# A change to a kernel

A Trainium2 kernel in raw Bass. Each change is traced through the code before it is run; then its result is given, and at the end why.

## The inputs

From the reference program:

~~~python
D_MODEL = 1024
BATCH = 1
SEQ = 256
DEPTH = 2
GRID_W = 64
CTX_LEN = 256
NA_HEADS = 8
NA_HEAD_DIM = 64
NA_WIN_ROWS = 8
NA_WIN_COLS = 16
NA_RPB_ROWS = 2 * NA_WIN_ROWS - 1
NA_RPB_COLS = 2 * NA_WIN_COLS - 1
GQA_HEADS = 8
GQA_KV_HEADS = 2
GQA_HEAD_DIM = 64
Q_BLOCK = 128
ROPE_THETA = 10000.0
HY_WIDTH = 512
HY_SHORT = 3
HY_FILTER_BANDS = 8
HY_FILTER_EMB = 1 + 2 * HY_FILTER_BANDS
HY_FILTER_HIDDEN = 64
HY_FAST_DECAY = 0.3
HY_SLOW_DECAY = 1.5
HY_DECAY_TARGET = 1e-2
PEER_HEADS = 8
PEER_NKEYS = 128
PEER_EXPERTS = PEER_NKEYS * PEER_NKEYS
PEER_DKEY = 256
PEER_TOPK = 16
PEER_CHUNK = 128
N_BRANCHES = 3
NA_WIDTH = NA_HEADS * NA_HEAD_DIM
GQA_Q_WIDTH = GQA_HEADS * GQA_HEAD_DIM
GQA_KV_WIDTH = GQA_KV_HEADS * GQA_HEAD_DIM
IN_SPLITS = (NA_WIDTH, NA_WIDTH, NA_WIDTH, GQA_Q_WIDTH, GQA_KV_WIDTH, GQA_KV_WIDTH, 3 * HY_WIDTH, N_BRANCHES * D_MODEL)
IN_COLS = sum(IN_SPLITS)
ALPHA = (2 * DEPTH) ** 0.25
BETA = (8 * DEPTH) ** -0.25
LN_EPS = 1e-5
RMS_EPS = 1e-6
~~~

The reference program's inputs, by name, type and shape:

~~~text
x: float32 [1, 256, 1024]
c: float32 [1, 1024]
ctx: float32 [1, 256, 1024]
c_ctx: float32 [1024]
w_ada: float32 [2, 1024, 6144]
b_ada: float32 [2, 6144]
w_in: float32 [2, 1024, 6912]
na_rpb: float32 [2, 8, 15, 31]
gqa_q_gain: float32 [2, 64]
gqa_k_gain: float32 [2, 64]
hy_short_w: float32 [2, 3, 1536]
hy_short_b: float32 [2, 1536]
hy_f_w1: float32 [2, 17, 64]
hy_f_b1: float32 [2, 64]
hy_f_freq1: float32 [2, 64]
hy_f_w2: float32 [2, 64, 64]
hy_f_b2: float32 [2, 64]
hy_f_freq2: float32 [2, 64]
hy_f_w3: float32 [2, 64, 1024]
hy_f_b3: float32 [2, 1024]
hy_bias: float32 [2, 512]
w_br_a: float32 [2, 512, 1024]
w_br_b: float32 [2, 512, 1024]
w_br_c: float32 [2, 512, 1024]
w_out: float32 [2, 1024, 1024]
ln1_g: float32 [2, 1024]
ln1_b: float32 [2, 1024]
peer_w_q: float32 [2, 1024, 2048]
peer_sub_keys: float32 [2, 2, 128, 128]
peer_u: float32 [2, 16384, 1024]
peer_v: float32 [2, 16384, 1024]
ln2_g: float32 [2, 1024]
ln2_b: float32 [2, 1024]
~~~

## The kernel

This version passes the check below. Parts that the changes do not touch are left out, as marked.

~~~python
import math
from contextlib import ExitStack
import numpy as np
import concourse.bass as bass
from concourse import mybir
f32 = mybir.dt.float32
u32 = mybir.dt.uint32
ALU = mybir.AluOpType
ACT = mybir.ActivationFunctionType
AX = mybir.AxisListType
P = 128
D = 1024
KT = D // P
DEPTH = 2
TX = 256
NT = 2 * TX // P
GRID_W = 64
ROWS = TX // GRID_W
HEADS, DH = 8, 64
KVH = 2
HY = 512
CT = HY // P
FREQ_TILES = 4
EMB, HID = 17, 64
RPB_R, RPB_C = 15, 31
PEER_H, NKEYS, TOPK = 8, 128, 16
HP = 2 * PEER_H
SLOTS = PEER_H * TOPK
EXPERTS = NKEYS * NKEYS
IN_COLS = 6912
ALPHA = (2 * DEPTH) ** 0.25
LN_EPS, RMS_EPS = 1e-5, 1e-6
SCALE = DH ** -0.5
BC = 512
MASKED = -1.0e30
LOWEST = -3.0e38
TWO_PI = 2.0 * math.pi
PI_A = 6.28125
PI_B = float(np.float32(np.round((TWO_PI - PI_A) * 2 ** 22) / 2 ** 22))
PI_C = TWO_PI - PI_A - PI_B
ROUNDER = 1.5 * 2.0 ** 23
PI_IN = 3.1415925
NB = 8
QA, KA, VA_, QB, KVB, X0, X1, XV, GATES = 0, 512, 1024, 1536, 2048, 2304, 2816, 3328, 3840
class Steps:
    def __init__(self, eng, sem):
        self.eng, self.sem, self.n = eng, sem, 0
    def __call__(self, ins):
        self.n += 1
        ins.then_inc(self.sem, 1)
        self.eng.wait_ge(self.sem, self.n)
def program(nc, a, scratch, out):
    ctx = ExitStack()
    with ctx:
        def sb(name, shape, dt=f32):
            return ctx.enter_context(nc.sbuf_tensor(name, shape, dt))
        def sem(name):
            return ctx.enter_context(nc.semaphore(name))
        arena = sb("arena", [P, 200 * 256])
        def at(kib, *dims, dt=None):
            n = int(np.prod(dims))
            o = int(kib * 256)
            assert o + n <= 200 * 256
            v = arena[:, o:o + n]
            if dt is not None:
                v = v.bitcast(dt)
            if len(dims) > 1:
                names = "abcde"[:len(dims)]
                v = v.rearrange(f"p ({' '.join(names)}) -> p {' '.join(names)}", **dict(zip(names, dims)))
            return v
        ps = ctx.enter_context(nc.psum_tensor("ps", [P, 8, 512], f32))
# ... lines 72 to 81 left out
        S = dict(nc=nc, a=a, scratch=scratch, out=out, sb=sb, sem=sem, at=at, ps=ps, x=x, ident=ident,
# ... lines 83 to 87 left out
            def _(pool):
                pool.memset(ident[:], 0.0).then_inc(setup_done, 1)
                pool.memset(ones[:], 1.0).then_inc(setup_done, 1)
                pool.memset(eps_ln[:], LN_EPS).then_inc(setup_done, 1)
                pool.memset(ones_but_first[:], 1.0).then_inc(setup_done, 1)
                pool.wait_ge(setup_done, 4)
                pool.memset(ones_but_first[0:1, :], 0.0).then_inc(setup_done, 1)
                pool.affine_select(out=ident[:], in_=ident[:], compare_op=ALU.not_equal, fill=1.0, base=0,
                                   pattern=[[-1, P]], channel_multiplier=1).then_inc(setup_done, 1)
                pool.wait_ge(setup_done, 6)
            @block.sync
            def _(sp):
                sp.dma_start(x[:, 0:2, :], a["x"][0].rearrange("(t p) d -> p t d", p=P)).then_inc(consts_loaded, 16)
                sp.dma_start(x[:, 2:4, :], a["ctx"][0].rearrange("(t p) d -> p t d", p=P)).then_inc(consts_loaded, 16)
                sp.dma_start(rope_cos[:], a["k_cos"]).then_inc(consts_loaded, 16)
                sp.dma_start(rope_sin[:], a["k_sin"]).then_inc(consts_loaded, 16)
                sp.dma_start(iota16[:], a["k_iota"]).then_inc(consts_loaded, 16)
                sp.wait_ge(consts_loaded, 80)
        for l in range(DEPTH):
            for stage in (modulation_and_filter, mixer, peer):
                own, sems = ExitStack(), []
                def stage_sem(name):
                    sems.append(nc.alloc_semaphore(name=name))
                    return sems[-1]
                with own:
                    stage(l, {**S, "sem": stage_sem, "own": own})
# ... lines 114 to 116 left out
def modulation_and_filter(l, S):
    nc, a, at, ps = S["nc"], S["a"], S["at"], S["ps"]
    def sem(name):
        return S["sem"](f"{name}_f{l}")
    NBLK = 6 * D // BC
    ring = at(32, 2, KT, BC)
    ksp = at(64, 6, HY)
    F = at(76, 4, 6, P)
    G = at(88, FREQ_TILES, TX)
# ... lines 126 to 151 left out
    SPECTRA = (0, 1, 3, 4, 5)
    N_LOADS = 14
    with nc.Block() as block:
        @block.sync
        def _(sp):
            for b in range(NBLK):
                if b >= 2:
                    sp.wait_ge(block_used, b - 1)
                sp.dma_start(ring[:, b % 2], a["w_ada"][l].rearrange("(p t) n -> p t n", t=KT)[:, :, b * BC:(b + 1) * BC]
                             ).then_inc(block_in[b % 2], 16)
            sp.wait_ge(ada_added, NBLK)
            sp.dma_start(S["scratch"]["mod"][l], brow[0:2, :]).then_inc(mod_stored, 16)
            sp.wait_ge(mod_stored, 16)
        @block.gpsimd
        def _(pool):
            pool.memset(hid[HID:HID + 1, 5, :], 1.0).then_inc(ones_row, 1)
            col = lambda name: a[name][l].rearrange("(h o) -> h o", o=1)
            for dst, src in ((cin[:, 0, :], a["c"][0].rearrange("(p t) -> p t", t=KT)),
                             (cin[:, 1, :], a["c_ctx"].rearrange("(p t) -> p t", t=KT)),
                             (zT[0:EMB, :], a["k_z"]), (w1[0:EMB, :], a["hy_f_w1"][l]), (w2[0:HID, :], a["hy_f_w2"][l]),
                             (vecs[0:HID, 0:1], col("hy_f_b1")), (vecs[0:HID, 1:2], col("hy_f_freq1")),
                             (vecs[0:HID, 2:3], col("hy_f_b2")), (vecs[0:HID, 3:4], col("hy_f_freq2")),
                             (w3[0:HID, :], a["hy_f_w3"][l]), (w3[HID:HID + 1, :], a["hy_f_b3"][l:l + 1, :]),
                             (dec, a["k_decay"]), (F, a["k_fwd"]),
                             (brow[0:2, :], a["b_ada"][l].partition_broadcast(2))):
                pool.dma_start(dst, src).then_inc(loaded, 16)
        @block.scalar
        def _(act):
            act.dma_start(G, a["k_inv"]).then_inc(inverse_in, 16)
            act.wait_ge(loaded, 16 * N_LOADS)
            act.activation(csig, cin, ACT.Sigmoid).then_inc(sig_ready, 1)
            for i in range(2):
                act.wait_ge(arg_ready, i + 1)
                act.activation(hid[0:HID, 4 + i], hid[0:HID, 0], ACT.Sin).then_inc(sin_ready, 1)
            for i in range(4):
                act.wait_ge(k_ready, i + 1)
                if i:
                    act.wait_ge(abs_used, i)
                act.activation(kabs, kk[:, i], ACT.Abs).then_inc(abs_ready, 1)
            act.wait_ge(inverse_in, 16)
        @block.vector
        def _(dve):
            step = Steps(dve, dve_step)
            dve.wait_ge(sig_ready, 1)
            dve.tensor_tensor(csilu, cin, csig, ALU.mult).then_inc(silu_ready, 1)
            arg, turns = hid[0:HID, 0], hid[0:HID, 1]
            def add_bias(b):
                part = b * BC // D
                dve.wait_ge(ada_ready, b + 1)
                dve.scalar_tensor_tensor(out=brow[0:2, b * BC:(b + 1) * BC], in0=ps[0:2, b % 2, :],
                                         scalar=1.0 if part in (1, 4) else 0.0, in1=brow[0:2, b * BC:(b + 1) * BC],
                                         op0=ALU.add, op1=ALU.add).then_inc(ada_added, 1)
            dve.wait_ge(loaded, 16 * N_LOADS)
            for i in range(2):
                dve.wait_ge(hidden_ps, i + 1)
                if i:
                    dve.wait_ge(sin_ready, i)
                step(dve.tensor_scalar(arg, ps[0:HID, 7, 0:TX], vecs[0:HID, 2 * i:2 * i + 1],
                                       vecs[0:HID, 2 * i + 1:2 * i + 2], ALU.add, ALU.mult))
                step(dve.tensor_scalar(turns, arg, 1.0 / TWO_PI, ROUNDER, ALU.mult, ALU.add))
                step(dve.tensor_scalar(turns, turns, ROUNDER, None, ALU.subtract))
                for part in (PI_A, PI_B, PI_C):
                    step(dve.scalar_tensor_tensor(out=arg, in0=turns, scalar=-part, in1=arg, op0=ALU.mult, op1=ALU.add))
                dve.tensor_scalar(arg, arg, PI_IN, -PI_IN, ALU.min, ALU.max).then_inc(arg_ready, 1)
                add_bias(i)
            for i in range(4):
                dve.wait_ge(k_ps, i + 1)
                dve.tensor_tensor(kk[:, i], ps[:, 2 + i, :], dec[:, i // 2], ALU.mult).then_inc(k_ready, 1)
            add_bias(2)
            dve.wait_ge(norm_ready, 1)
            step(dve.reciprocal(rnorm, ps[:, 6, :]))
            for n, m in enumerate(SPECTRA):
                dve.wait_ge(spec_ps, n + 1)
                dve.tensor_tensor(ksp[:, m], ps[:, 2 + n % 4, :], rnorm, ALU.mult).then_inc(spec_ready, 1)
            for b in range(3, NBLK):
                add_bias(b)
        @block.tensor
        def _(pe):
            def ada(b):
                pe.wait_ge(block_in[b % 2], 16 * (b // 2 + 1))
                if b >= 2:
                    pe.wait_ge(ada_added, b - 1)
                for k in range(KT):
                    last = pe.matmul(ps[0:2, b % 2, :], csilu[:, :, k], ring[:, b % 2, k, :],
                                     start=(k == 0), stop=(k == KT - 1))
                last.then_inc(ada_ready, 1)
                pe.wait_ge(ada_ready, b + 1)
                pe.sem_inc(block_used, 1)
            pe.wait_ge(loaded, 16 * N_LOADS)
            pe.matmul(ps[0:HID, 7, 0:TX], w1[0:EMB, :], zT[0:EMB, :], start=True, stop=True).then_inc(hidden_ps, 1)
            pe.wait_ge(silu_ready, 1)
            ada(0)
            pe.wait_ge(sin_ready, 1)
            pe.matmul(ps[0:HID, 7, 0:TX], w2[0:HID, :], hid[0:HID, 4, :], start=True, stop=True).then_inc(hidden_ps, 1)
            ada(1)
            pe.wait_ge(sin_ready, 2)
            pe.wait_ge(ones_row, 1)
            for i in range(4):
                t, half = i // 2, i % 2
                pe.matmul(ps[:, 2 + i, :], hid[0:HID + 1, 5, t * P:(t + 1) * P], w3[0:HID + 1, half * HY:(half + 1) * HY],
                          start=True, stop=True).then_inc(k_ps, 1)
            ada(2)
            for i in range(4):
                pe.wait_ge(abs_ready, i + 1)
                w = S["ones_but_first"] if i == 1 else S["ones"]
                ins = pe.matmul(ps[:, 6, :], w[:], kabs, start=(i == 0), stop=(i == 3))
                ins.then_inc(abs_used, 1)
            pe.wait_ge(abs_used, 4)
            pe.sem_inc(norm_ready, 1)
            pe.wait_ge(k_ready, 4)
            for n, m in enumerate(SPECTRA):
                if n >= 4:
                    pe.wait_ge(spec_ready, n - 3)
                for i in range(4):
                    last = pe.matmul(ps[:, 2 + n % 4, :], F[:, i, m, :], kk[:, i], start=(i == 0), stop=(i == 3))
                last.then_inc(spec_ps, 1)
            for b in range(3, NBLK):
                ada(b)
def layer_norm_tail(dve, act_sqrt, step, r, stats, mv, sd, gain, shift, dst):
    step(dve.bn_stats(stats[:, 0, :], r[:, 0:512]))
    step(dve.bn_stats(stats[:, 1, :], r[:, 512:1024]))
    dve_ins = dve.bn_aggr(mv, stats.rearrange("p a b -> p (a b)"))
    act_sqrt(dve_ins)
    step(dve.reciprocal(sd, sd))
    step(dve.tensor_scalar(r, r, mv[:, 0:1], sd, ALU.subtract, ALU.mult))
    step(dve.tensor_tensor(r, r, gain, ALU.mult))
    return dve.tensor_tensor(dst, r, shift, ALU.add)
def mixer(l, S):
    nc, a, at, ps, x, ident = S["nc"], S["a"], S["at"], S["ps"], S["x"], S["ident"]
    def sem(name):
        return S["sem"](f"{name}_m{l}")
    need_ctx = l < DEPTH - 1
    NS = 2 if need_ctx else 1
    NQ = NS * TX
    NQT = NQ // P
# ... lines 287 to 289 left out
    F = at(76, 4, 6, P)
    G = at(88, FREQ_TILES, TX)
# ... lines 292 to 318 left out
    resid = at(76, 2, D)
    sbn = lambda n, shape: S["own"].enter_context(nc.sbuf_tensor(f"{n}_m{l}", shape, f32))
# ... lines 321 to 331 left out
    N_IN = 14
# ... lines 333 to 335 left out
    N_SMALL = 4 + 4 + 1 + 2 + 1
# ... lines 337 to 357 left out
    N_CONV = 12
    def first_of(kind):
        return next(j for j, job in enumerate(jobs) if job[0] == kind)
    units = [(br, s, h) for br in "ab" for s in range(NS) for h in range(HEADS)]
    NV = 2 * len(units)
    def gt_index(t, part):
        return 2 * t + part if t < NQT else 2 * NQT + (t - NQT)
    def keys_of(s):
        return (0, 4) if s == 0 else (2, 2)
    T_LAG, E_LAG, O_LAG = 3, 3, 5
    with nc.Block() as block:
        @block.sync
        def _(sp):
            for i, (c0, w) in enumerate(zip(blocks, widths)):
                if i >= 2:
                    sp.wait_ge(block_used, i - 1)
                src = (a["w_in"][l].rearrange("(p k) n -> p k n", k=KT) if i < N_IN else
                       a["w_out"][l].rearrange("(k p) n -> p k n", p=P))
                sp.dma_start(ring[:, i % 2, :, 0:w], src[:, :, c0:c0 + w]
                             ).then_inc(block_in[i % 2], 16)
        @block.gpsimd
        def _(pool):
            mod = S["scratch"]["mod"][l]
            for i, part in enumerate((1, 0)):
                for s in range(2):
                    pool.dma_start(modc[:, i, s, :], mod[s, part * D:(part + 1) * D].rearrange("(p k) -> p k", k=KT)
                                   ).then_inc(small_in, 16)
            for j in range(3):
                pool.dma_start(convw[:, j, :], a["hy_short_w"][l, j].rearrange("(c p) -> p c", p=P),
                               allow_slow_non_contiguous=True).then_inc(small_in, 16)
            pool.dma_start(convw[:, 3, :], a["hy_short_b"][l].rearrange("(c p) -> p c", p=P),
                           allow_slow_non_contiguous=True).then_inc(small_in, 16)
            pool.dma_start(hyb[:], a["hy_bias"][l].rearrange("(c p) -> p c", p=P),
                           allow_slow_non_contiguous=True).then_inc(small_in, 16)
            pool.dma_start(gains[:, 0, :], a["gqa_q_gain"][l].partition_broadcast(P)).then_inc(small_in, 16)
            pool.dma_start(gains[:, 1, :], a["gqa_k_gain"][l].partition_broadcast(P)).then_inc(small_in, 16)
            pool.dma_start(mask[:], a["k_mask"]).then_inc(small_in, 16)
            n = HEADS * RPB_R
            pool.memset(pad[:], 0.0).then_inc(pad_cleared, 1)
            pool.wait_ge(pad_cleared, 1)
            pool.dma_start(pad[0:n, GRID_W - 16:GRID_W - 16 + RPB_C], a["na_rpb"][l].rearrange("h r c -> (h r) c")
                           ).then_inc(rpb_step, 16)
            pool.wait_ge(rpb_step, 16)
            sc = S["scratch"]["rpb"][l]
            padv = pad[0:n, 0:1]
            shifted = bass.AP(padv.tensor, padv.offset + GRID_W - 1, [list(padv.ap[0]), [-1, GRID_W], [1, GRID_W]])
            pool.dma_start(sc, shifted).then_inc(rpb_step, 16)
            pool.wait_ge(rpb_step, 32)
            for h in range(HEADS):
                for r in range(ROWS):
                    half, row = r % 2, h * RPB_R + 7 - r
                    pool.dma_start(bias[64 * half:64 * half + 64, h, r // 2, :].rearrange("p (a b) -> p a b", a=ROWS),
                                   sc[row:row + ROWS].rearrange("a p b -> p a b")).then_inc(bias_in, 16)
            pool.wait_ge(o_ready, len(units))
            brs = [a[n][l].rearrange("(k p) n -> p k n", p=P) for n in ("w_br_a", "w_br_b", "w_br_c")]
            pool.dma_start(wbr[0], brs[0]).then_inc(br_in[0], 16)
            pool.dma_start(wbr[1], brs[1]).then_inc(br_in[1], 16)
            for s in range(NS):
                pool.dma_start(g1[:, s, :], mod[s, 2 * D:3 * D].partition_broadcast(P)).then_inc(vec_in, 16)
            pool.dma_start(ln_g, a["ln1_g"][l].partition_broadcast(P)).then_inc(vec_in, 16)
            pool.dma_start(ln_b, a["ln1_b"][l].partition_broadcast(P)).then_inc(vec_in, 16)
            pool.wait_ge(br_ps, KT)
            pool.dma_start(wbr[0], brs[2]).then_inc(br_in[0], 16)
# ... lines 421 to 502 left out
        def _(dve):
# ... lines 504 to 543 left out
            dve.scalar_tensor_tensor(out=b3, in0=b3, scalar=1.0 / SCALE,
                                     in1=mask[:].unsqueeze(1).broadcast_to([P, HEADS * 2 * ROWS, GRID_W]),
                                     op0=ALU.mult, op1=ALU.add).then_inc(bias_ready, 1)
            for t in range(NT):
                h0 = 0 if t < NQT else 8
# ... lines 549 to 551 left out
                if h0:
                    step(dve.memset(ms[:, t, 0:8], 1.0))
            dve.tensor_scalar(ms[:], ms[:], 1.0 / DH, RMS_EPS, ALU.mult, ALU.add).then_inc(ms_ready, 1)
            dve.wait_ge(root_ready, 1)
            step(dve.reciprocal(rs[:], rs[:]))
# ... lines 557 to 600 left out
            for n in range(3 * KT):
# ... lines 602 to 606 left out
                else:
                    step(dve.tensor_tensor(sg[:, n % 2, :], sg[:, n % 2, :], ps[:, 2 + n % 2, 0:NQ], ALU.mult))
                    dve.tensor_tensor(mT[:, j, :], mT[:, j, :], sg[:, n % 2, :], ALU.add).then_inc(merged, 1)
            dve.wait_ge(vec_in, 16 * (NS + 2))
            for t in range(NQT):
# ... lines 612 to 618 left out
                def root(ins):
                    ins.then_inc(var_ready, 1)
                    dve.wait_ge(sd_ready, t + 1)
# ... lines 622 to 624 left out
        def _(pe):
# ... lines 626 to 632 left out
            def arrived(i):
                pe.wait_ge(block_in[i % 2], 16 * (i // 2 + 1))
            def done_with(ins, sem_, n):
                ins.then_inc(sem_, 1)
                pe.wait_ge(sem_, n)
                pe.sem_inc(block_used, 1)
            def job(j):
# ... lines 640 to 669 left out
            def u_spectrum(s):
                pe.wait_ge(un_ready, 2 * s + 2)
                if s >= 1:
                    pe.wait_ge(yspec_ready, s)
                for m in range(FREQ_TILES):
                    for t in range(2):
                        last = pe.matmul(ps[:, 2 + m, :], F[:, 2 * t, m, :], un[:, 2 * s + t, :],
                                         start=(t == 0), stop=(t == 1))
                last.then_inc(uspec_ps, 1)
            def y_time(s):
                pe.wait_ge(yspec_ready, s + 1)
                if s == 0:
                    pe.wait_ge(un_ready, NQT)
                else:
                    pe.wait_ge(hy_done, s)
                for c in range(CT):
                    for m in range(FREQ_TILES):
                        last = pe.matmul(ps[:, 6 + c // 2, (c % 2) * TX:(c % 2 + 1) * TX], ysp[:, m, c * P:(c + 1) * P],
                                         G[:, m, :], start=(m == 0), stop=(m == FREQ_TILES - 1))
                    if c % 2:
                        last.then_inc(ytime_ps, 1)
# ... lines 691 to 714 left out
            pe.wait_ge(gt_ready, gt_index(NT - 1, 1) + 1)
            pe.wait_ge(proj_act, len(jobs))
            pe.wait_ge(hy_done, NS)
            pe.wait_ge(bias_ready, 1)
            for v in range(NV + O_LAG + 1):
                if v < NV:
# ... lines 721 to 727 left out
                    pe.matmul(ps[:, v % 4, 0:n * P], q[r0:r0 + 64, h // 2, c0:c0 + P], kk[:, k0 * P:(k0 + n) * P],
                              start=True, stop=True).then_inc(scores_ps, 1)
                w = v - T_LAG
                if 0 <= w < NV:
# ... lines 732 to 739 left out
                if 0 <= o < NV and o % 2 == 1:
# ... lines 741 to 751 left out
                    last.then_inc(o_ps, 1)
            pe.wait_ge(o_ready, len(units))
            for n in range(3 * KT):
                b, j = n // KT, n % KT
# ... lines 756 to 778 left out
            for t in range(NQT):
                if t >= 2:
                    pe.wait_ge(out_read, t - 1)
                for half in range(2):
                    for k in range(KT):
                        last = pe.matmul(ps[:, 2 * (t % 2) + half, :], mT[:, k, t * P:(t + 1) * P], ring[:, half, k, :],
                                         start=(k == 0), stop=(k == KT - 1))
                last.then_inc(out_ps, 1)
def peer(l, S):
    nc, a, at, ps, x, ident = S["nc"], S["a"], S["at"], S["ps"], S["x"], S["ident"]
    def sem(name):
        return S["sem"](f"{name}_p{l}")
    last_layer = l == DEPTH - 1
    NQT = 2 if last_layer else 4
    NS = NQT // 2
    NQ = NQT * P
    hT = at(16, KT, NT * P)
    ring = at(32, 2, KT, BC)
    diag = at(32, NB, P)
    h2 = at(64, NT, D)
    s_all = at(80, NT, HP, NKEYS)
    s_left = at(112, HP, NKEYS)
    cand = at(120, PEER_H, TOPK * TOPK)
    cand_left = at(128, PEER_H, TOPK * TOPK)
    onehot = at(136, SLOTS, TOPK)
    resid = at(144, D)
    skn = at(148, 2, P)
    skT = at(149, 2, NKEYS)
    mod2 = at(152, 2, 2, D)
    g2 = at(152, 2, D)
    ln_g, ln_b = at(160, D), at(164, D)
    rows = at(168, NB, D)
    qT = at(168, 2, 4, NT * P)
    sbn = lambda n, shape, dt=f32: S["own"].enter_context(nc.sbuf_tensor(f"{n}_p{l}", shape, dt))
    tv = sbn("tv", [P, HP, TOPK])
# ... lines 814 to 816 left out
    bp = sbn("bp", [P, PEER_H, TOPK], u32)
    part_i = at(37, 2, SLOTS, dt=u32)
    part_f = at(38, 2, SLOTS)
    chosen = at(39, 2, SLOTS)
    gsum = sbn("gsum", [P, PEER_H])
    gate = at(40, 2, PEER_H, TOPK)
    idx = sbn("idx", [P, 2, SLOTS], u32)
    idx_now = sbn("idx_now", [P, 2, NB], u32)
    act_in = sbn("act_in", [P, SLOTS])
    act_out = sbn("act_out", [P, SLOTS])
    stats, mv, sd = sbn("stats", [P, 2, 6]), sbn("mv", [P, 2]), sbn("sd", [P, 1])
    block_in = [sem(f"wq_in{i}") for i in range(2)]
    block_used = sem("wq_used")
    mod_in, vec_in = sem("mod_in"), sem("vec_in")
    h_ready, ht_ps, ht_ready = sem("h_ready"), sem("ht_ps"), sem("ht_ready")
    key_in, key_ps, key_ready = sem("key_in"), sem("key_ps"), sem("key_ready")
    q_ps, q_ready, s_ps, s_ready = sem("q_ps"), sem("q_ready"), sem("s_ps"), sem("s_ready")
    exp_in, exp_out, idx_ready = sem("exp_in"), sem("exp_out"), sem("idx_ready")
    idx_copied, slot_free = sem("idx_copied"), sem("slot_free")
    gathered = [sem(f"gathered{b}") for b in range(NB)]
    h_in_ps = sem("h_in_ps")
    u_used, v_used = sem("u_rows_used"), sem("v_rows_used")
    gelu_ready, weight_ready, diag_ready = sem("gelu_ready"), sem("weight_ready"), sem("diag_ready")
    acc_read, var_ready, sd_ready, norm_done = sem("acc_read"), sem("var_ready"), sem("sd_ready"), sem("norm_done")
    stored = sem("stored")
    dve_step = sem("dve_step")
    U, V = 0, 1
    ITERS = SLOTS // (2 * NB)
    with nc.Block() as block:
        @block.sync
        def _(sp):
            mod = S["scratch"]["mod"][l]
            for s in range(NS):
                sp.dma_start(mod2[:, 0, s, :], mod[s, 4 * D:5 * D].partition_broadcast(P)).then_inc(mod_in, 16)
                sp.dma_start(mod2[:, 1, s, :], mod[s, 3 * D:4 * D].partition_broadcast(P)).then_inc(mod_in, 16)
            sp.dma_start(skn, a["peer_sub_keys"][l].rearrange("q k d -> k q d")).then_inc(key_in, 16)
            for b in range(4):
                if b >= 2:
                    sp.wait_ge(block_used, b - 1)
                sp.dma_start(ring[:, b % 2], a["peer_w_q"][l].rearrange("(k p) n -> p k n", p=P)[:, :, b * BC:(b + 1) * BC]
                             ).then_inc(block_in[b % 2], 16)
            sp.wait_ge(h_ready, NQT)
            for s in range(NS):
                sp.dma_start(g2[:, s, :], mod[s, 5 * D:6 * D].partition_broadcast(P)).then_inc(vec_in, 16)
            sp.dma_start(ln_g, a["ln2_g"][l].partition_broadcast(P)).then_inc(vec_in, 16)
            sp.dma_start(ln_b, a["ln2_b"][l].partition_broadcast(P)).then_inc(vec_in, 16)
            if last_layer:
                for t in range(NQT):
                    sp.wait_ge(norm_done, t + 1)
                    sp.dma_start(S["out"][0, t * P:(t + 1) * P, :], x[:, t, :]).then_inc(stored, 16)
                sp.wait_ge(stored, 16 * NQT)
        @block.gpsimd
        def _(pool):
            tables = [a["peer_u"].rearrange("l e d -> (l e) d"), a["peer_v"].rearrange("l e d -> (l e) d")]
            pool.wait_ge(s_ready, 4 * NQT)
            def gather(t, kind, i, first):
                for b in range(2 * NB):
                    if b % NB == 0:
                        pool.tensor_copy(idx_now[:, b // NB, :], idx[:, t % 2, bass.ds(i * (2 * NB) + b, NB)]
                                         ).then_inc(idx_copied, 1)
                        pool.wait_ge(idx_copied, (2 * t + kind) * 2 * ITERS + i * 2 + b // NB + 1)
                    if first and b < NB:
                        if kind == V:
                            pool.wait_ge(u_used, t * SLOTS + SLOTS - NB + b + 1)
                        elif t > 0:
                            pool.wait_ge(v_used, (t - 1) * SLOTS + SLOTS - NB + b + 1)
                    else:
                        pool.wait_ge(v_used if kind == V else u_used, i * (2 * NB) + (t * SLOTS + b - NB + 1))
                        pool.sem_inc(slot_free, 1)
                    pool.indirect_dma_start(out=rows[:, b % NB, :], out_offset=None, in_=tables[kind],
                                            in_offset=bass.IndirectOffsetOnAxis(ap=idx_now[:, b // NB, b % NB:b % NB + 1], axis=0),
                                            ).then_inc(gathered[b % NB], 16)
            for t in range(NQT):
                pool.wait_ge(idx_ready, t + 1)
                for kind in (U, V):
                    gather(t, kind, 0, True)
                    with pool.Fori(1, ITERS) as i:
                        gather(t, kind, i, False)
        @block.scalar
        def _(act):
            def scores_out(act, b):
                for t in range(NQT):
                    n = b * NQT + t
                    act.wait_ge(s_ps, n + 1)
                    act.activation(s_all[:, t, 4 * b:4 * b + 4, :], ps[:, 4 + n % 4, :].rearrange("p (a b) -> p a b", b=P),
                                   ACT.Copy).then_inc(s_ready, 1)
            def take_exp(act, t):
                act.wait_ge(exp_in, t + 1)
                act.activation(gate[:, t % 2], bv[:], ACT.Exp).then_inc(exp_out, 1)
            def take_root(act, t):
                act.wait_ge(var_ready, t + 1)
                act.activation(sd[:], mv[:, 1:2], ACT.Sqrt, bias=S["eps_ln"][:]).then_inc(sd_ready, 1)
            for n in range(2 * NQT):
                t, k0 = n // 2, 4 * (n % 2)
                act.wait_ge(ht_ps, n + 1)
                act.activation(hT[:, k0:k0 + 4, t * P:(t + 1) * P], ps[:, 4 + n % 4, :].rearrange("p (a b) -> p a b", b=P),
                               ACT.Copy).then_inc(ht_ready, 1)
            act.wait_ge(key_ps, 1)
            act.activation(skT, ps[:, 0, 0:2 * P].rearrange("p (a b) -> p a b", b=P), ACT.Copy).then_inc(key_ready, 1)
            for b in range(4):
                for c in range(4):
                    n = 4 * b + c
                    act.wait_ge(q_ps, n + 1)
                    if b >= 2 and c == 0:
                        act.wait_ge(s_ps, NQT * (b - 1))
                    act.activation(qT[:, b % 2, c, 0:NQ], ps[:, 2 + n % 2, 0:NQ], ACT.Copy).then_inc(q_ready, 1)
                if b >= 1:
                    scores_out(act, b - 1)
            scores_out(act, 3)
            for t in range(NQT):
                if t == 0:
                    take_exp(act, 0)
                if t > 0:
                    act.wait_ge(u_used, t * SLOTS)
                act.activation(ps[:, 0, :], h2[:, t, 0:512], ACT.Copy)
                act.activation(ps[:, 1, :], h2[:, t, 512:1024], ACT.Copy).then_inc(h_in_ps, 1)
                act.wait_ge(u_used, (t + 1) * SLOTS)
                act.activation(act_out[:], act_in[:], ACT.Gelu).then_inc(gelu_ready, 1)
                act.wait_ge(weight_ready, t + 1)
                def diagonals(i, first):
                    for b in range(NB):
                        if not (first and t == 0):
                            act.wait_ge(v_used, i * NB + (t * SLOTS + b - NB + 1))
                        act.activation(diag[:, b, :], ident[:], ACT.Copy, scale=act_out[:, bass.ds(i * NB + b, 1)]
                                       ).then_inc(diag_ready, 1)
                diagonals(0, True)
                with act.Fori(1, SLOTS // NB) as i:
                    diagonals(i, False)
                if t + 1 < NQT:
                    take_exp(act, t + 1)
                if t > 0:
                    take_root(act, t - 1)
            take_root(act, NQT - 1)
        @block.vector
        def _(dve):
            step = Steps(dve, dve_step)
            dve.wait_ge(mod_in, 32 * NS)
            for t in range(NQT):
                step(dve.tensor_tensor(h2[:, t, :], x[:, t, :], mod2[:, 0, t // 2, :], ALU.mult))
                dve.tensor_tensor(h2[:, t, :], h2[:, t, :], mod2[:, 1, t // 2, :], ALU.add).then_inc(h_ready, 1)
            def best16(values, left, top, pos, n):
                for j in range(n):
# ... lines 959 to 970 left out
            def top_k(t):
                best16(s_all[:, t], s_left, tv[:], ti[:], HP)
                step(dve.tensor_copy(tif, ti[:]))
                pair = lambda z, p: z.rearrange("p (h q) k -> p h q k", q=2)[:, :, p, :]
                shape = [P, PEER_H, TOPK, TOPK]
                step(dve.tensor_tensor(cand.rearrange("p h (i j) -> p h i j", i=TOPK),
                                       pair(tv[:], 0).unsqueeze(3).broadcast_to(shape),
                                       pair(tv[:], 1).unsqueeze(2).broadcast_to(shape), ALU.add))
                best16(cand, cand_left, bv[:], bp[:], PEER_H)
                step(dve.tensor_copy(gsum[:], bv[:, :, 0]))
                dve.tensor_tensor(bv[:], bv[:], gsum[:].unsqueeze(2).broadcast_to([P, PEER_H, TOPK]), ALU.subtract
                                  ).then_inc(exp_in, 1)
                pos = bp[:].rearrange("p h k -> p (h k)")
                dve.tensor_scalar(part_i[:, 0, :], pos, 4, None, ALU.logical_shift_right)
                step(dve.tensor_scalar(part_i[:, 1, :], pos, 15, None, ALU.bitwise_and))
                step(dve.tensor_copy(part_f, part_i))
                for p in range(2):
                    step(dve.tensor_tensor(onehot, part_f[:, p, :].unsqueeze(2).broadcast_to([P, SLOTS, TOPK]),
                                           S["iota16"][:].unsqueeze(1).broadcast_to([P, SLOTS, TOPK]), ALU.is_equal))
                    oh = onehot.rearrange("p (h k) j -> p h k j", h=PEER_H)
                    step(dve.tensor_tensor(oh, oh, pair(tif, p).unsqueeze(2).broadcast_to(shape), ALU.mult))
                    step(dve.tensor_reduce(chosen[:, p, :], onehot, AX.X, ALU.add))
                step(dve.tensor_scalar(chosen[:, 0, :], chosen[:, 0, :], float(NKEYS), float(l * EXPERTS), ALU.mult, ALU.add))
                step(dve.tensor_tensor(chosen[:, 0, :], chosen[:, 0, :], chosen[:, 1, :], ALU.add))
                dve.tensor_copy(idx[:, t % 2, :], chosen[:, 0, :]).then_inc(idx_ready, 1)
                dve.wait_ge(exp_out, t + 1)
                step(dve.tensor_reduce(gsum[:], gate[:, t % 2], AX.X, ALU.add))
                step(dve.reciprocal(gsum[:], gsum[:]))
                step(dve.tensor_tensor(gate[:, t % 2], gate[:, t % 2],
                                       gsum[:].unsqueeze(2).broadcast_to([P, PEER_H, TOPK]), ALU.mult))
            dve.wait_ge(s_ready, 4 * NQT)
            top_k(0)
            dve.wait_ge(vec_in, 16 * (NS + 2))
            def take_sum(t):
                if t > 0:
                    dve.wait_ge(norm_done, t)
                dve.wait_ge(v_used, (t + 1) * SLOTS)
                dve.tensor_tensor(resid, ps[:, 2:4, :].rearrange("p a b -> p (a b)"), g2[:, t // 2, :], ALU.mult
                                  ).then_inc(acc_read, 1)
            def finish(t):
                dve.wait_ge(acc_read, t + 1)
                step(dve.scalar_tensor_tensor(out=resid, in0=x[:, t, :], scalar=ALPHA, in1=resid, op0=ALU.mult, op1=ALU.add))
                def root(ins):
                    ins.then_inc(var_ready, 1)
                    dve.wait_ge(sd_ready, t + 1)
                layer_norm_tail(dve, root, step, resid, stats[:], mv[:], sd[:], ln_g, ln_b, x[:, t, :]).then_inc(norm_done, 1)
            for t in range(NQT):
                dve.wait_ge(h_in_ps, t + 1)
                if t > 0:
                    take_sum(t - 1)
                    dve.wait_ge(diag_ready, t * SLOTS)
                def dot(i):
                    for b in range(NB):
                        dve.wait_ge(gathered[b], i * 16 + 16 * (t * 2 * (SLOTS // NB) + 1))
                        dve.scalar_tensor_tensor(out=rows[:, b, :], in0=rows[:, b, :], scalar=1.0,
                                                 in1=ps[:, 0:2, :].rearrange("p a b -> p (a b)"),
                                                 op0=ALU.mult, op1=ALU.mult,
                                                 accum_out=act_in[:, bass.ds(i * NB + b, 1)]).then_inc(u_used, 1)
                with dve.Fori(0, SLOTS // NB) as i:
                    dot(i)
                dve.wait_ge(gelu_ready, t + 1)
                dve.tensor_tensor(act_out[:], act_out[:], gate[:, t % 2].rearrange("p h k -> p (h k)"), ALU.mult
                                  ).then_inc(weight_ready, 1)
                if t + 1 < NQT:
                    top_k(t + 1)
                if t > 0:
                    finish(t - 1)
            take_sum(NQT - 1)
            finish(NQT - 1)
            dve.wait_ge(norm_done, NQT)
        @block.tensor
        def _(pe):
            for n in range(2 * NQT):
                t, k0 = n // 2, 4 * (n % 2)
                pe.wait_ge(h_ready, t + 1)
                if n >= 4:
                    pe.wait_ge(ht_ready, n - 3)
                for k in range(4):
                    last = pe.transpose(ps[:, 4 + n % 4, k * P:(k + 1) * P], h2[:, t, (k0 + k) * P:(k0 + k + 1) * P], ident[:])
                last.then_inc(ht_ps, 1)
            pe.wait_ge(key_in, 16)
            for q in range(2):
                last = pe.transpose(ps[:, 0, q * P:(q + 1) * P], skn[:, q, :], ident[:])
            last.then_inc(key_ps, 1)
            pe.wait_ge(ht_ready, 2 * NQT)
            pe.wait_ge(key_ready, 1)
            def scores(b):
                pe.wait_ge(q_ready, 4 * (b + 1))
                for t in range(NQT):
                    n = b * NQT + t
                    if n >= 4:
                        pe.wait_ge(s_ready, n - 3)
                    for c in range(4):
                        last = pe.matmul(ps[:, 4 + n % 4, c * P:(c + 1) * P], qT[:, b % 2, c, t * P:(t + 1) * P],
                                         skT[:, c % 2, :], start=True, stop=True)
                    last.then_inc(s_ps, 1)
            for b in range(4):
                pe.wait_ge(block_in[b % 2], 16 * (b // 2 + 1))
                for c in range(4):
                    n = 4 * b + c
                    if n >= 2:
                        pe.wait_ge(q_ready, n - 1)
                    for k in range(KT):
                        last = pe.matmul(ps[:, 2 + n % 2, 0:NQ], ring[:, b % 2, k, c * P:(c + 1) * P], hT[:, k, 0:NQ],
                                         start=(k == 0), stop=(k == KT - 1))
                    last.then_inc(q_ps, 1)
                pe.wait_ge(q_ps, 4 * (b + 1))
                pe.sem_inc(block_used, 1)
                if b >= 1:
                    scores(b - 1)
            scores(3)
            for t in range(NQT):
                if t > 0:
                    pe.wait_ge(acc_read, t)
                def add_rows(i, first, last):
                    for b in range(NB):
                        pe.wait_ge(gathered[b], i * 16 + 16 * ((2 * t + 1) * (SLOTS // NB) + 1))
                        pe.wait_ge(diag_ready, i * NB + (t * SLOTS + b + 1))
                        for n in range(2):
                            ins = pe.matmul(ps[:, 2 + n, :], diag[:, b, :], rows[:, b, n * 512:(n + 1) * 512],
                                            start=first and b == 0, stop=last and b == NB - 1)
                        ins.then_inc(v_used, 1)
                add_rows(0, True, False)
                with pe.Fori(1, SLOTS // NB - 1) as i:
                    add_rows(i, False, False)
                add_rows(SLOTS // NB - 1, False, True)
_INS = ['x', 'c', 'ctx', 'c_ctx', 'w_ada', 'b_ada', 'w_in', 'na_rpb', 'gqa_q_gain', 'gqa_k_gain', 'hy_short_w',
        'hy_short_b', 'hy_f_w1', 'hy_f_b1', 'hy_f_freq1', 'hy_f_w2', 'hy_f_b2', 'hy_f_freq2', 'hy_f_w3', 'hy_f_b3',
        'hy_bias', 'w_br_a', 'w_br_b', 'w_br_c', 'w_out', 'ln1_g', 'ln1_b', 'peer_w_q', 'peer_sub_keys', 'peer_u',
        'peer_v', 'ln2_g', 'ln2_b']
def _constants():
    f = np.float32
    L = TX
    t = np.linspace(0.0, 1.0, L, dtype=f)
    w = (f(2.0 * math.pi) * np.arange(L, dtype=f) / f(L)).astype(f)
    bands = np.linspace(1e-4, 7.0, 8, dtype=f)
    wb = (w[:, None] * bands[None]).astype(f)
    z = np.concatenate([t[:, None], np.cos(wb), -np.sin(wb)], axis=-1).astype(f)
    lo, hi = math.log(1e-2) / 1.5, math.log(1e-2) / 0.3
    deltas = np.abs(np.linspace(lo, hi, HY, dtype=f))
    decay = np.exp((-t[:, None] * deltas[None]).astype(f)).astype(f)
    N = 2 * L
    n = np.arange(L)
# ... lines 1114 to 1132 left out
    half = DH // 2
# ... lines 1134 to 1147 left out
    return {
        "k_z": ar(z.T), "k_decay": ar(decay.reshape(2, P, HY).transpose(1, 0, 2)), "k_fwd": ar(fwd), "k_inv": ar(inv),
        "k_cos": ar(cos), "k_sin": ar(sin), "k_mask": ar(np.concatenate([mask, mask])),
        "k_iota": ar(np.tile(np.arange(TOPK), (P, 1))),
    }
def kernel(**inputs):
# ... lines 1154 to 1157 left out
    for name, v in [(n, inputs[n]) for n in _INS] + list(_constants().items()):
        v = np.ascontiguousarray(v)
        arrays[f"in_{name}"] = v
        aps[name] = nc.dram_tensor(f"in_{name}", v.shape, mybir.dt.from_np(v.dtype), kind="ExternalInput").ap()
    out = nc.dram_tensor("out_x", (1, TX, D), f32, kind="ExternalOutput").ap()
    scratch = {
        "mod": [nc.dram_tensor(f"mod{l}", (2, 6 * D), f32, kind="Internal").ap() for l in range(DEPTH)],
        "rpb": [nc.dram_tensor(f"rpb{l}", (HEADS * RPB_R, GRID_W, GRID_W), f32, kind="Internal").ap() for l in range(DEPTH)],
# ... lines 1166 to 1170 left out
~~~

## The check

Each version is built for the chip and then run in the instruction-level simulator with its race detector on. The run must end, and the outputs must be finite and agree with the reference within bounds. A version can fail by a data race, a semaphore race, a deadlock, NaN or inf, wrong values, a read of memory that it has not written, or a refusal by the build. The simulator fills memory that was never written with NaN and refuses most reads of bytes that still belong to an earlier tile.

## Change 1, to the kernel above

~~~diff
--- before.py
+++ after.py
@@ -801,7 +801,7 @@
     cand = at(120, PEER_H, TOPK * TOPK)
     cand_left = at(128, PEER_H, TOPK * TOPK)
     onehot = at(136, SLOTS, TOPK)
-    resid = at(144, D)
+    resid, resid2 = at(144, D), at(44, D)
     skn = at(148, 2, P)
     skT = at(149, 2, NKEYS)
     mod2 = at(152, 2, 2, D)
@@ -835,13 +835,24 @@
     idx_copied, slot_free = sem("idx_copied"), sem("slot_free")
     gathered = [sem(f"gathered{b}") for b in range(NB)]
     h_in_ps = sem("h_in_ps")
-    u_used, v_used = sem("u_rows_used"), sem("v_rows_used")
+    u_used, v_by_pe, v_by_dve = sem("u_rows_used"), sem("v_rows_by_pe"), sem("v_rows_by_dve")
     gelu_ready, weight_ready, diag_ready = sem("gelu_ready"), sem("weight_ready"), sem("diag_ready")
     acc_read, var_ready, sd_ready, norm_done = sem("acc_read"), sem("var_ready"), sem("sd_ready"), sem("norm_done")
     stored = sem("stored")
     dve_step = sem("dve_step")
     U, V = 0, 1
-    ITERS = SLOTS // (2 * NB)
+    TURNS = SLOTS // NB
+    SHARED = 6
+    DVE_BUFS = (1, 4, 6)
+    PE_BUFS = tuple(b for b in range(NB) if b not in DVE_BUFS)
+    PE_ROWS = SHARED * NB + (TURNS - SHARED) * len(PE_BUFS)
+    DVE_ROWS = (TURNS - SHARED) * len(DVE_BUFS)
+    def v_used(t, turn, b, shared):
+        if not shared:
+            return v_by_pe, turn * NB + (t * PE_ROWS + b + 1)
+        mine, sem_, rows_ = (PE_BUFS, v_by_pe, PE_ROWS) if b in PE_BUFS else (DVE_BUFS, v_by_dve, DVE_ROWS)
+        before = t * rows_ + (SHARED * NB if b in PE_BUFS else 0)
+        return sem_, turn * len(mine) + (before - SHARED * len(mine) + mine.index(b) + 1)
     with nc.Block() as block:
         @block.sync
         def _(sp):
@@ -869,29 +880,38 @@
         def _(pool):
             tables = [a["peer_u"].rearrange("l e d -> (l e) d"), a["peer_v"].rearrange("l e d -> (l e) d")]
             pool.wait_ge(s_ready, 4 * NQT)
-            def gather(t, kind, i, first):
+            def gather(t, kind, i, first=False, shared=(False, False)):
                 for b in range(2 * NB):
-                    if b % NB == 0:
-                        pool.tensor_copy(idx_now[:, b // NB, :], idx[:, t % 2, bass.ds(i * (2 * NB) + b, NB)]
+                    turn, buf = b // NB, b % NB
+                    if buf == 0:
+                        pool.tensor_copy(idx_now[:, turn, :], idx[:, t % 2, bass.ds(i * (2 * NB) + b, NB)]
                                          ).then_inc(idx_copied, 1)
-                        pool.wait_ge(idx_copied, (2 * t + kind) * 2 * ITERS + i * 2 + b // NB + 1)
-                    if first and b < NB:
+                        pool.wait_ge(idx_copied, i * 2 + ((2 * t + kind) * TURNS + turn + 1))
+                    if first and turn == 0:
                         if kind == V:
                             pool.wait_ge(u_used, t * SLOTS + SLOTS - NB + b + 1)
                         elif t > 0:
-                            pool.wait_ge(v_used, (t - 1) * SLOTS + SLOTS - NB + b + 1)
+                            pool.wait_ge(*v_used(t - 1, TURNS - 1, buf, True))
                     else:
-                        pool.wait_ge(v_used if kind == V else u_used, i * (2 * NB) + (t * SLOTS + b - NB + 1))
+                        if kind == U:
+                            pool.wait_ge(u_used, i * (2 * NB) + (t * SLOTS + b - NB + 1))
+                        else:
+                            pool.wait_ge(*v_used(t, i * 2 + (turn - 1), buf, shared[turn]))
                         pool.sem_inc(slot_free, 1)
-                    pool.indirect_dma_start(out=rows[:, b % NB, :], out_offset=None, in_=tables[kind],
-                                            in_offset=bass.IndirectOffsetOnAxis(ap=idx_now[:, b // NB, b % NB:b % NB + 1], axis=0),
-                                            ).then_inc(gathered[b % NB], 16)
+                    pool.indirect_dma_start(out=rows[:, buf, :], out_offset=None, in_=tables[kind],
+                                            in_offset=bass.IndirectOffsetOnAxis(ap=idx_now[:, turn, buf:buf + 1], axis=0),
+                                            ).then_inc(gathered[buf], 16)
             for t in range(NQT):
                 pool.wait_ge(idx_ready, t + 1)
-                for kind in (U, V):
-                    gather(t, kind, 0, True)
-                    with pool.Fori(1, ITERS) as i:
-                        gather(t, kind, i, False)
+                gather(t, U, 0, first=True)
+                with pool.Fori(1, TURNS // 2) as i:
+                    gather(t, U, i)
+                gather(t, V, 0, first=True)
+                with pool.Fori(1, SHARED // 2) as i:
+                    gather(t, V, i)
+                gather(t, V, SHARED // 2, shared=(False, True))
+                with pool.Fori(SHARED // 2 + 1, TURNS // 2) as i:
+                    gather(t, V, i, shared=(True, True))
         @block.scalar
         def _(act):
             def scores_out(act, b):
@@ -933,15 +953,20 @@
                 act.wait_ge(u_used, (t + 1) * SLOTS)
                 act.activation(act_out[:], act_in[:], ACT.Gelu).then_inc(gelu_ready, 1)
                 act.wait_ge(weight_ready, t + 1)
-                def diagonals(i, first):
-                    for b in range(NB):
-                        if not (first and t == 0):
-                            act.wait_ge(v_used, i * NB + (t * SLOTS + b - NB + 1))
+                def diagonals(i, bufs, before):
+                    for b in bufs:
+                        if before:
+                            act.wait_ge(*v_used(before[0], before[1], b, before[2]))
                         act.activation(diag[:, b, :], ident[:], ACT.Copy, scale=act_out[:, bass.ds(i * NB + b, 1)]
                                        ).then_inc(diag_ready, 1)
-                diagonals(0, True)
-                with act.Fori(1, SLOTS // NB) as i:
-                    diagonals(i, False)
+                for b in range(NB):
+                    last_turn = None if t == 0 else (t - 1, TURNS - 1, True) if b in PE_BUFS else (t - 1, SHARED - 1, False)
+                    diagonals(0, (b,), last_turn)
+                with act.Fori(1, SHARED) as i:
+                    diagonals(i, range(NB), (t, i - 1, False))
+                diagonals(SHARED, PE_BUFS, (t, SHARED - 1, False))
+                with act.Fori(SHARED + 1, TURNS) as i:
+                    diagonals(i, PE_BUFS, (t, i - 1, True))
                 if t + 1 < NQT:
                     take_exp(act, t + 1)
                 if t > 0:
@@ -1004,11 +1029,26 @@
             def take_sum(t):
                 if t > 0:
                     dve.wait_ge(norm_done, t)
-                dve.wait_ge(v_used, (t + 1) * SLOTS)
-                dve.tensor_tensor(resid, ps[:, 2:4, :].rearrange("p a b -> p (a b)"), g2[:, t // 2, :], ALU.mult
+                dve.wait_ge(v_by_pe, (t + 1) * PE_ROWS)
+                dve.wait_ge(v_by_dve, (t + 1) * DVE_ROWS)
+                dve.tensor_tensor(resid, ps[:, 2:4, :].rearrange("p a b -> p (a b)"), g2[:, t // 2, :], ALU.mult)
+                dve.tensor_tensor(resid2, ps[:, 4:6, :].rearrange("p a b -> p (a b)"), g2[:, t // 2, :], ALU.mult
                                   ).then_inc(acc_read, 1)
+            def add_rows(t, i, first=False):
+                acc = ps[:, 4:6, :].rearrange("p a b -> p (a b)")
+                for n, b in enumerate(DVE_BUFS):
+                    dve.wait_ge(gathered[b], i * 16 + 16 * ((2 * t + 1) * TURNS + 1))
+                    w = act_out[:, bass.ds(i * NB + b, 1)]
+                    if first and n == 0:
+                        ins = dve.tensor_scalar(acc, rows[:, b, :], w, None, ALU.mult)
+                    else:
+                        dve.wait_ge(v_by_dve, i * len(DVE_BUFS) + (t * DVE_ROWS - SHARED * len(DVE_BUFS) + n))
+                        ins = dve.scalar_tensor_tensor(out=acc, in0=rows[:, b, :], scalar=w, in1=acc,
+                                                       op0=ALU.mult, op1=ALU.add)
+                    ins.then_inc(v_by_dve, 1)
             def finish(t):
                 dve.wait_ge(acc_read, t + 1)
+                step(dve.tensor_tensor(resid, resid, resid2, ALU.add))
                 step(dve.scalar_tensor_tensor(out=resid, in0=x[:, t, :], scalar=ALPHA, in1=resid, op0=ALU.mult, op1=ALU.add))
                 def root(ins):
                     ins.then_inc(var_ready, 1)
@@ -1018,15 +1058,15 @@
                 dve.wait_ge(h_in_ps, t + 1)
                 if t > 0:
                     take_sum(t - 1)
-                    dve.wait_ge(diag_ready, t * SLOTS)
+                    dve.wait_ge(diag_ready, t * PE_ROWS)
                 def dot(i):
                     for b in range(NB):
-                        dve.wait_ge(gathered[b], i * 16 + 16 * (t * 2 * (SLOTS // NB) + 1))
+                        dve.wait_ge(gathered[b], i * 16 + 16 * (t * 2 * TURNS + 1))
                         dve.scalar_tensor_tensor(out=rows[:, b, :], in0=rows[:, b, :], scalar=1.0,
                                                  in1=ps[:, 0:2, :].rearrange("p a b -> p (a b)"),
                                                  op0=ALU.mult, op1=ALU.mult,
                                                  accum_out=act_in[:, bass.ds(i * NB + b, 1)]).then_inc(u_used, 1)
-                with dve.Fori(0, SLOTS // NB) as i:
+                with dve.Fori(0, TURNS) as i:
                     dot(i)
                 dve.wait_ge(gelu_ready, t + 1)
                 dve.tensor_tensor(act_out[:], act_out[:], gate[:, t % 2].rearrange("p h k -> p (h k)"), ALU.mult
@@ -1035,6 +1075,10 @@
                     top_k(t + 1)
                 if t > 0:
                     finish(t - 1)
+                dve.wait_ge(weight_ready, t + 1)
+                add_rows(t, SHARED, first=True)
+                with dve.Fori(SHARED + 1, TURNS) as i:
+                    add_rows(t, i)
             take_sum(NQT - 1)
             finish(NQT - 1)
             dve.wait_ge(norm_done, NQT)
@@ -1082,18 +1126,22 @@
             for t in range(NQT):
                 if t > 0:
                     pe.wait_ge(acc_read, t)
-                def add_rows(i, first, last):
-                    for b in range(NB):
-                        pe.wait_ge(gathered[b], i * 16 + 16 * ((2 * t + 1) * (SLOTS // NB) + 1))
-                        pe.wait_ge(diag_ready, i * NB + (t * SLOTS + b + 1))
-                        for n in range(2):
-                            ins = pe.matmul(ps[:, 2 + n, :], diag[:, b, :], rows[:, b, n * 512:(n + 1) * 512],
-                                            start=first and b == 0, stop=last and b == NB - 1)
-                        ins.then_inc(v_used, 1)
-                add_rows(0, True, False)
-                with pe.Fori(1, SLOTS // NB - 1) as i:
-                    add_rows(i, False, False)
-                add_rows(SLOTS // NB - 1, False, True)
+                def add_rows(i, bufs, turn_rows, before, first=False, last=False):
+                    for n, b in enumerate(bufs):
+                        pe.wait_ge(gathered[b], i * 16 + 16 * ((2 * t + 1) * TURNS + 1))
+                        pe.wait_ge(diag_ready, i * turn_rows + (before + n + 1))
+                        for half in range(2):
+                            ins = pe.matmul(ps[:, 2 + half, :], diag[:, b, :], rows[:, b, half * 512:(half + 1) * 512],
+                                            start=first and n == 0, stop=last and n == len(bufs) - 1)
+                        ins.then_inc(v_by_pe, 1)
+                all_, own = range(NB), len(PE_BUFS)
+                before = t * PE_ROWS + SHARED * (NB - own)
+                add_rows(0, all_, NB, t * PE_ROWS, first=True)
+                with pe.Fori(1, SHARED) as i:
+                    add_rows(i, all_, NB, t * PE_ROWS)
+                with pe.Fori(SHARED, TURNS - 1) as i:
+                    add_rows(i, PE_BUFS, own, before)
+                add_rows(TURNS - 1, PE_BUFS, own, before, last=True)
 _INS = ['x', 'c', 'ctx', 'c_ctx', 'w_ada', 'b_ada', 'w_in', 'na_rpb', 'gqa_q_gain', 'gqa_k_gain', 'hy_short_w',
         'hy_short_b', 'hy_f_w1', 'hy_f_b1', 'hy_f_freq1', 'hy_f_w2', 'hy_f_b2', 'hy_f_freq2', 'hy_f_w3', 'hy_f_b3',
         'hy_bias', 'w_br_a', 'w_br_b', 'w_br_c', 'w_out', 'ln1_g', 'ln1_b', 'peer_w_q', 'peer_sub_keys', 'peer_u',
~~~

### Trace

1. Hunks in order.
- `resid2 = at(44, D)` takes arena 44 to 48 KiB.
- `v_used` becomes `v_by_pe` and `v_by_dve` plus a helper function. TURNS = 16, SHARED = 6, PE_BUFS = (0,2,3,5,7), DVE_BUFS = (1,4,6). PE_ROWS = 6·8 + 10·5 = 98 and DVE_ROWS = 30.
- Pool `gather` waits through the helper and splits the V loop into turns 0-1, 2-5, 6-7 and 8-15.
- ACT `diagonals` makes 8 per turn for six turns, then 5 per turn.
- DVE `take_sum` reads banks 2-3 and 4-5. A new DVE `add_rows` accumulates into banks 4-5, and `finish` adds `resid2`.
- The DVE loop puts `add_rows` after `top_k(t + 1)` and `finish(t - 1)`.
- PE `add_rows` takes all buffers for turns 0-5 and PE_BUFS after that.

2. Space for `resid2`. `ring = at(32, 2, KT, BC)` covers 32-64 KiB, so bytes 44-48 are old weight blocks. `diag` ends at 36 and `gate` at 41, so neither overlaps. `resid2` is first written in `take_sum(0)`, long after the q projections, because DVE has passed `dve.wait_ge(s_ready, 4 * NQT)`, and the scores follow every read of `ring`. Lines 814 to 816 are left out and could place something in the arena; this is not guessed at.

3. Do banks 4-5 collide with other users? The scores used banks 4 to 7, and ACT read them before raising `s_ready`; DVE waits for all of those. From then on ACT writes banks 0-1 and PE writes 2-3, so 4-5 belong to DVE alone. The new `scalar_tensor_tensor` has `rows` in SBUF and `acc` in PSUM, so only one PSUM tensor input, and its fp32 output is a 4-byte dtype. The Trainium skill's PSUM page permits both. The first write is `tensor_scalar` without reading `acc`, so no unwritten bank is read.

4. Helper values. Unshared turn 5, b = 7 at t = 0: 40 + 8 = 48, the end of the six full turns. Shared turn 6, buffer 0: 30 + (48 - 30 + 0 + 1) = 49, next in line. Turn 15, buffer 7: 75 + 18 + 5 = 98 = PE_ROWS. DVE turn 6, buffer 1: 18 + (0 - 18 + 0 + 1) = 1. Turn 15, buffer 6: 45 - 18 + 3 = 30. The counts agree.

5. Diagonal counts on PE. Turn 0, first row waits for `diag_ready` 1. Turn 6 uses `before` = 0 + 6·3 = 18, so 6·5 + 18 + 1 = 49. Turn 15 ends at 75 + 18 + 5 = 98. `idx_copied` for V at t = 0, i = 3, turn 1: 6 + (16 + 1 + 1) = 24, the eighth V copy after 16 for U. These hold.

6. Does `acc_read` cover the first `tensor_tensor` in `take_sum`? Only the second increments. Both run on VectorE, whose queue the PSUM page calls strict FIFO, and the pipeline drains after each op, so the second completion follows the first's read of banks 2-3.

7. `act_out` is now also read by DVE. It is written by DVE itself, covered by `dve.wait_ge(weight_ready, t + 1)`. The next Gelu waits for `u_used` (t + 1)·128, raised by dots that follow `take_sum`'s wait for all 30 DVE rows, so the overwrite is ordered.

8. Can the new DVE work start when the others need it? Trace t = 0 after `weight_ready` reaches 1. NQT is 4 in layer 0, so `if t + 1 < NQT` sends DVE into `top_k(1)`. That call raises `exp_in` to 2, then `idx_ready` to 2, and stops at `dve.wait_ge(exp_out, t + 1)` with value 2. `add_rows(t, SHARED, first=True)` lies behind this on the same queue.

9. Who raises `exp_out` to 2? ACT did `take_exp(act, 0)` before token 0. `take_exp(act, t + 1)` for t = 0 stands after `with act.Fori(SHARED + 1, TURNS)`, so after every diagonal through turn 15. The question is whether ACT can reach turn 15 with no DVE row added.

10. Run turns 0-5. Pool gathers all eight buffers, PE consumes all eight, and `v_by_pe` reaches 48 without DVE. Turn 6 gathers wait for `v_used(0, 5, b, False)`, at most 48, so all eight rows of turn 6 arrive. PE consumes its five and `v_by_pe` reaches 53.

11. Turn 7 on Pool. Buffer 0 waits for `v_by_pe` 49, is met, and is gathered. Buffer 1 is a DVE buffer: `pool.wait_ge(*v_used(t, i * 2 + (turn - 1), buf, shared[turn]))` is `v_by_dve` >= 1. The only increment is in DVE's `add_rows`, behind `exp_out` 2. Pool issues in program order, so buffers 2 to 7 of turn 7 are never gathered.

12. PE and ACT follow. PE adds turn 7, buffer 0, making `v_by_pe` 54, then for buffer 2 waits for `gathered[2]` = 16·(16 + 8) = 384, which stays at 368. ACT finishes the turn 7 diagonals, since turn 6 is consumed, makes turn 8 buffer 0 after 54, and stops at buffer 2, which needs `v_by_pe` 55. It never leaves the loop, so `take_exp(act, 1)` is not issued.

13. Could another path break this? `exp_out` has no other increment, and `v_by_dve` has none outside `add_rows`. The ring is: DVE waits for ACT's exponential, ACT for PE's turn 7 row in buffer 2, PE for Pool's gather, and Pool for DVE's turn 6 row. In the old code the V stage had no DVE part, so `top_k` could wait there harmlessly.

14. The remaining place, `finish(t - 1)` ahead of `add_rows`, has the same shape for t > 0: it waits for `sd_ready` from `take_root`, which ACT also issues after the diagonals. It is never reached, since token 0 stops first.

15. Weighing. Steps 2 to 7 close, with counts, banks and operands consistent, apart from the unseen allocations. The ring of step 13 depends on no timing: it occurs on every schedule at the first token of layer 0's `peer`, before any new DVE accumulation runs. The forecast is a deadlock with Pool at `v_by_dve` >= 1 and DVE at `exp_out` >= 2.

Verdict before the run: it deadlocks (chance of passing: 2 in 100).

### Result

The version deadlocked.

~~~text
DeadlockException: Deadlock detected!
simulate(): machine quiescent with 8 timeline(s) still parked — deadlock:
  Core 0: ACT waits for PE, PE waits for PL, PL waits for DVE, DVE waits for ACT.
  The program has branches, so an instruction said to be still to come may never run.
  Core 0: ACT is stuck at I-15261 (FusedRegOps, just before kernel.py:960): v_rows_by_pe_p0 (Sem132) is 54 and must be >= 55. PE I-8970 (Matmult, kernel.py:1134) adds 1 on each pass of its loop, and PE is stuck in that loop at I-8973; 87 more instructions would add to it.
  Core 0: PE is stuck at I-8973 (RegisterAlu, just before kernel.py:1134): gathered2_p0 (Sem124) is 368 and must be >= 384. PL I-4226 (DMACopy, kernel.py:901) would add 16, but comes 5 instructions after I-4218, where PL is stuck; 38 more instructions would add to it.
  Core 0: PL is stuck at I-4218 (EventSemaphore, just before kernel.py:901): v_rows_by_dve_p0 (Sem133) is 0 and must be >= 1. DVE I-7693 (TensorScalarPtr, kernel.py:1043) would add 1, but comes 4 instructions after I-7685, where DVE is stuck; 23 more instructions would add to it.
  Core 0: DVE is stuck at I-7685 (TensorReduce, kernel.py:1022): exp_out_p0 (Sem118) is 1 and must be >= 2. ACT I-6703 (Activation, kernel.py:925) would add 1, but comes 14 instructions after I-15261, where ACT is stuck; 2 more instructions would add to it.
  ... the rest is left out
~~~

## Trying a fix

Step 13's ring stands: DVE lacks `exp_out_p0` 2, ACT `v_rows_by_pe_p0` 55, PE `gathered2_p0` 384, Pool `v_rows_by_dve_p0` 1. ACT must serve DVE before the shared turns; step 14's `take_root` moves too. Moving the DVE rows ahead of `top_k` would waste the six unshared turns.

~~~diff
--- before.py
+++ after.py
@@ -965,11 +965,11 @@
                 with act.Fori(1, SHARED) as i:
                     diagonals(i, range(NB), (t, i - 1, False))
-                diagonals(SHARED, PE_BUFS, (t, SHARED - 1, False))
-                with act.Fori(SHARED + 1, TURNS) as i:
-                    diagonals(i, PE_BUFS, (t, i - 1, True))
                 if t + 1 < NQT:
                     take_exp(act, t + 1)
                 if t > 0:
                     take_root(act, t - 1)
+                diagonals(SHARED, PE_BUFS, (t, SHARED - 1, False))
+                with act.Fori(SHARED + 1, TURNS) as i:
+                    diagonals(i, PE_BUFS, (t, i - 1, True))
             take_root(act, NQT - 1)
         @block.vector
~~~

Turns 0 to 5 need no DVE row, so ACT reaches `take_exp` and then `take_root`, in the order in which DVE asks for them. DVE raises `exp_in` and `var_ready` without needing a later diagonal, then reaches `add_rows`. `gate` alternates by token, and the row and diagonal counts stay as they were. What remains is a hidden race, or an arena tile on the left-out lines that overlaps `resid2`. Chance of passing: 88 in 100.

The patched version passed the check.

The pass confirms that moving both ACT waits ends the deadlock; the patched version was not run on a chip, and `take_root`'s move was not tested alone. The patch cures the fault. ACT now issues no shared-turn diagonal of a token until DVE has asked for whichever of the exponential and the root that token has. "ACT must serve DVE before the shared turns" is too strict: the calls could also follow turn 6's diagonals, which need no DVE row.

## Why change 1 failed

The deciding rule is in the code and the message: an engine's program passes a wait only when the semaphore reaches the value, and nothing queued behind the wait can raise it. In the earlier kernel the V stage needed only Pool, PE and ACT, so DVE could wait for the exponential there. A chip would hang likewise, as the only increments sit behind unsatisfiable waits (not run).

The trace in hindsight. Steps 8 to 13 decided it and hold; step 11 placed Pool's stop exactly. Step 14's second hazard, `finish(t - 1)` waiting for `sd_ready` behind the diagonals, is real in the printed code but was not reached; the patched version removes it too, since `take_root` moved with `take_exp`. The failing run stopped before any instruction of DVE's `add_rows`, so it tested none of steps 3, 6 and 7. The patched version ran that code and passed. The check also found no conflict over `resid2`, which step 2 had left open, though the omitted lines stay unseen.

To carry over. When part of a stage moves to another engine, list what that engine waits for ahead of the new work in its queue, and check that each producer can signal without the new work's results, including through the buffer-reuse waits.
